# A change to a kernel

A Trainium2 kernel in raw Bass. Each change is traced through the code before it is run; then its result is given, and at the end why.

## The inputs

From the reference program:

~~~python
D_MODEL = 1024
BATCH = 1
SEQ = 512
DEPTH = 2
DEC_BATCH = 1
DEC_SEQ = 2048
PAST_LEN = 128
H_A = 6
HEAD_A = 64
A_W = H_A * HEAD_A
LORA_W = 64
LORA_A = 64
DECAY_SCALE = math.exp(-0.5)
H_B = 6
D_NOPE = 64
D_ROPE = 32
D_QK = D_NOPE + D_ROPE
D_V = 64
B_W = H_B * D_V
Q_RANK = 192
KV_RANK = 128
ROPE_THETA = 10000.0
Q_BLOCK = 128
C_GROUPS = 4
C_W = 256
C_GW = C_W // C_GROUPS
CHUNK = 128
D_MIX = A_W + B_W + C_W
CONV_W = 3
A_CONV_COLS = 3 * A_W + 2 * LORA_W + 2 * LORA_A
IN_COLS = A_CONV_COLS + A_W + Q_RANK + KV_RANK + D_ROPE + B_W + 3 * C_W
NORM_EPS = 1e-6
GN_EPS = 64e-5
kernel_name = "hybrid_rwkv7_mla_gmlp_encoder"
_drawn_inputs = setup_inputs
def setup_inputs(seed: int = 0) -> dict:
    key = jax.random.key(seed)
    ks = jax.random.split(key, 32)
    n = lambda i, shape: jax.random.normal(ks[i], shape, jnp.float32)
    D = D_MODEL
    conv_base = jnp.array([0.25, 1.0, 0.25], jnp.float32)[None, :, None]
    return {
        'x_prompt': n(0, (BATCH, SEQ, D)),
        'x_sample': n(1, (DEC_BATCH, DEC_SEQ, D)),
        'c_prompt': n(2, (BATCH, D)),
        'c_sample': n(3, (DEC_BATCH, D)),
        'norm_w': 1.0 + 0.02 * n(4, (DEPTH, D)),
        'ada_w': n(5, (DEPTH, D, 3 * D)) * (0.5 * D ** -0.5),
        'ada_b': 0.1 * n(6, (DEPTH, 3 * D)),
        'w_in': n(7, (DEPTH, D, IN_COLS)) * D ** -0.5,
        'conv_a': conv_base + 0.1 * n(8, (DEPTH, CONV_W, A_CONV_COLS)),
        'decay_w0': 0.5 * n(9, (DEPTH, 2, A_W)),
        'decay_up': n(10, (DEPTH, 2, LORA_W, A_W)) * (0.5 * LORA_W ** -0.5),
        'iclr_a0': 0.5 * n(11, (DEPTH, 2, A_W)),
        'iclr_up': n(12, (DEPTH, 2, LORA_A, A_W)) * (0.5 * LORA_A ** -0.5),
        'k_k': 0.85 + 0.05 * n(13, (DEPTH, A_W)),
        'k_a': 1.0 + 0.05 * n(14, (DEPTH, A_W)),
        'r_k': 0.1 * n(15, (DEPTH, H_A, HEAD_A)),
        'gn_w': 1.0 + 0.02 * n(16, (DEPTH, A_W)),
        'gn_b': 0.02 * n(17, (DEPTH, A_W)),
        'q_norm_w': 1.0 + 0.02 * n(18, (DEPTH, Q_RANK)),
        'w_uq': n(19, (DEPTH, Q_RANK, H_B * D_QK)) * Q_RANK ** -0.5,
        'kv_norm_w': 1.0 + 0.02 * n(20, (DEPTH, KV_RANK)),
        'w_ukv': n(21, (DEPTH, KV_RANK, H_B * (D_NOPE + D_V))) * KV_RANK ** -0.5,
        'qk_q_norm_w': 1.0 + 0.02 * n(22, (DEPTH, D_QK)),
        'qk_k_norm_w': 1.0 + 0.02 * n(23, (DEPTH, D_QK)),
        'sgu_ln_w': 1.0 + 0.02 * n(24, (DEPTH, C_W)),
        'sgu_ln_b': 0.02 * n(25, (DEPTH, C_W)),
        'w_s': n(26, (DEPTH, C_GROUPS, CHUNK, CHUNK)) * (0.5 * CHUNK ** -0.5),
        'b_s': 1.0 + 0.1 * n(27, (DEPTH, C_GROUPS, CHUNK)),
        'w_out': n(28, (DEPTH, D_MIX, D)) * D_MIX ** -0.5,
    }
def setup_inputs(seed=0):
    import zlib
    import numpy as np
    out = dict(_drawn_inputs(seed))
    spreads = {}
    factors = {'norm_w': 3.784,
     'decay_up': 3.206,
     'k_k': 200.0,
     'k_a': 3.819,
     'gn_w': 187.608,
     'gn_b': 190.743,
     'q_norm_w': 26.461,
     'w_uq': 3.477,
     'kv_norm_w': 29.683,
     'qk_q_norm_w': 29.965,
     'qk_k_norm_w': 27.729,
     'sgu_ln_w': 52.528,
     'sgu_ln_b': 48.112,
     'b_s': 12.842}
    for name, (base, spread) in spreads.items():
        noise = np.random.default_rng([zlib.crc32(name.encode()), seed]).standard_normal(out[name].shape)
        drawn = base * np.exp(spread * noise) if base else spread * noise
        out[name] = __import__('jax').numpy.asarray(drawn.astype(out[name].dtype))
    for name, factor in factors.items():
        out[name] = (out[name] * factor).astype(out[name].dtype)
    return out
~~~

## The kernel

This version passes the check below. Parts that the changes do not touch are left out, as marked.

~~~python
import itertools
import math
from contextlib import ExitStack, contextmanager
import numpy as np
import concourse.bass as bass
from concourse import mybir
F32 = mybir.dt.float32
ALU = mybir.AluOpType
ACT = mybir.ActivationFunctionType
AX = mybir.AxisListType
P = 128
D = 1024
KD = D // P
T0, T1 = 512, 2048
T = T0 + T1
# ... lines 16 to 18 left out
NT = T // P
LAYERS = 2
HA, DH = 6, 64
BA = HA * DH // P
CH = 64
NCONV = 11
# ... lines 25 to 27 left out
HB, DQK, DN, DR, DV = 6, 96, 64, 32, 64
QR, KVR = 192, 128
CW, CG, CGW = 256, 4, 64
Z_CQ, Z_CKV, Z_KR, Z_GB, Z_U, Z_V, Z_GC, WT = 0, 192, 320, 352, 736, 992, 1248, 1504
# ... lines 32 to 36 left out
K_ID, K_BD, K_MA, K_KX, K_LV, K_RST, K_HS, K_HT, K_ALL = np.cumsum(
# ... lines 38 to 41 left out
    def __init__(self, banks=8, base=0):
        self.order, self.at, self.n, self.banks, self.base = [], {}, {"act": 0, "dve": 0}, banks, base
# ... lines 44 to 66 left out
class Chain:
    def __init__(self, eng, sem):
        self.eng, self.sem, self.n = eng, sem, 0
    def link(self, ins):
        self.n += 1
        ins.then_inc(self.sem, 1)
        return self.n
    def wait(self, n=None):
        self.eng.wait_ge(self.sem, self.n if n is None else n)
def build(nc, d):
    ctx = ExitStack()
    with ctx:
        def sb(name, shape, c=ctx):
            return c.enter_context(nc.sbuf_tensor(name, shape, F32))
        ps = ctx.enter_context(nc.psum_tensor("ps", [P, 8, 512], F32))
        kc = sb("kc", [P, K_ALL])
# ... lines 83 to 86 left out
        ident = kc[:, K_ID:K_ID + P]
# ... lines 88 to 115 left out
def modulation_columns(v, ps, col, amod, summed):
    made = ps[:, BANK_M:BANK_M + 2, 0:16].rearrange("p c (b m s) -> p b s c m", b=2, s=2)
    column = lambda at: col[:, at:at + KD].rearrange("p (c m) -> p c m", c=2).unsqueeze(1).to_broadcast([P, 2, 2, 4])
    scale, shift = (amod[:, :, n, :].rearrange("p s (c m) -> p s c m", c=2) for n in range(2))
# ... lines 120 to 123 left out
def feature_projection(l, wf, wt, wt_in, cols, sg, nc, d, ps, kc, col, amod, eps, ident):
    NS, NO = 4, 4
    blocks = list(range(NFB))
    uses = Uses()
    order = []
# ... lines 129 to 146 left out
    with ExitStack() as ctx:
        def sb(name, shape):
            return ctx.enter_context(nc.sbuf_tensor(f"feat{l}_" + name, shape, F32))
# ... lines 150 to 161 left out
        with stage(nc, "x_in zeroed square_sums roots normed filled act_out dve_out edges centre tapped conv kept0 kept1 o0 o1 o2 o3 g0 g1 first0 first1 first2 first3 "
# ... lines 163 to 168 left out
            part, wf_in = (part0, part1, part2, part3, part4), (wf0, wf1, wf2, wf3, wf4)
# ... lines 170 to 253 left out
            def _(a):
# ... lines 255 to 264 left out
                def middle(g, m):
# ... lines 266 to 269 left out
                    a.activation(co[n % NO][:, 0:width(g)], z[n % NS][:, 1:1 + width(g)], ACT.Copy,
                                 scale=col[:, C_CONV + NCONV + m:C_CONV + NCONV + m + 1]).then_inc(centre, 1)
# ... lines 272 to 402 left out
def token_projection(l, wt, wt_in, nc, d, ps, kc, col, amod, eps, ident):
    NC8 = G // CH
    NB, NH = 3, 3
    HALF = (slice(0, CH), slice(CH, P))
# ... lines 407 to 415 left out
        for pair in range(2):
# ... lines 417 to 437 left out
    with ExitStack() as ctx:
        def sb(name, shape):
            return ctx.enter_context(nc.sbuf_tensor(f"prep{l}_" + name, shape, F32))
# ... lines 441 to 462 left out
        with stage(nc, "up h_in0 h_in1 h_in2 rk_in0 rk_in1 val_in low_in ga_in z_filled z_out piece_sent0 piece_sent1 piece_sent2 "
# ... lines 464 to 583 left out
            def _(a):
# ... lines 585 to 596 left out
                def powers(g, e):
                    a.wait_ge(decayed, 2 * g + e + 1)
                    at = 1 if e == 0 else 0
                    a.activation(pw[:, :, :, at:at + CH], ip[:, :, :].rearrange("p m (c t) -> p m c t", t=CH), ACT.Exp, scale=-DECAY).then_inc(inverse, 1)
                    a.activation(ip[:, :, :], ip[:, :, :], ACT.Exp, scale=DECAY).then_inc(inverse, 1)
                def blocks_out(g, e):
                    if g:
                        a.wait_ge(l_sent, 16 * 2 * TPG * g)
                    for pair in range(2):
                        u = ("L", g, e, pair, 1)
                        a.wait_ge(filled, uses.ready(u))
                        b0 = uses.bank(("L", g, e, pair, 0))
# ... lines 609 to 614 left out
                def turn(g):
                    a.wait_ge(solved, g + 1)
                    a.activation(M[:, :, :].rearrange("p c (h i) -> p c h i", h=2), Z[:, :, :].rearrange("p i (h c) -> p c h i", h=2), ACT.Copy).then_inc(turned, 1)
                def blend(g, e):
                    a.wait_ge(mixed, 2 * g + e + 1)
                    for m in range(BA):
                        a.activation(aa[:, m, :], aa[:, m, :], ACT.Identity, scale=col[:, C_KA + m:C_KA + m + 1], bias=km[:, m:m + 1]).then_inc(blended, 1)
                a.wait_ge(ready, 1)
                for g in range(NG):
# ... lines 624 to 627 left out
                    for b in range(BA):
                        a.activation(kk[:, b, :], rk_in[g % 2][:, BA + b, :], ACT.Copy, scale=col[:, C_KK + b:C_KK + b + 1]).then_inc(keys, 1)
                    a.wait_ge(keys, BA * (g + 1))
                    a.activation(tmp[:, :, :], kk[:, :, :], ACT.Square).then_inc(squares, 1)
# ... lines 632 to 637 left out
                    a.activation(norm[:, :], ps[0:HA, uses.bank(("norm", g, 0)), :], ACT.Sqrt).then_inc(act_out, 2)
# ... lines 639 to 673 left out
            def _(pe):
# ... lines 675 to 695 left out
                def blocks(g, e):
                    pe.wait_ge(scaled_out, 2 * g + e + 1)
                    for pair in range(2):
                        bank_free(("L", g, e, pair, 0))
                        bank_free(("L", g, e, pair, 1))
                        b0 = uses.bank(("L", g, e, pair, 0))
# ... lines 702 to 712 left out
                for g in range(NG):
# ... lines 714 to 735 left out
                    for m in range(BA):
                        u = ("inv", g, m)
                        pe.matmul(bank_free(u), kc[0:HA, K_HT + m * P:K_HT + (m + 1) * P], norm[:, :], start=True, stop=True).then_inc(filled, 1)
# ... lines 739 to 755 left out
            def _(v):
# ... lines 757 to 801 left out
                def solve(g):
                    v.wait_ge(m_in, 16 * 2 * (g + 1))
                    if g:
                        v.wait_ge(x_sent, 16 * 2 * g)
                        v.wait_ge(turned, g)
# ... lines 807 to 826 left out
                for m in range(BA):
                    v.tensor_scalar(rkb[:, m, :], kc[:, K_BD:K_BD + P], col[:, C_RK + m:C_RK + m + 1], None, ALU.mult).then_inc(ready, 1)
# ... lines 829 to 859 left out
def rwkv_scan(l, nc, d, ps, kc, col, amod, eps, ident):
    NH2 = 2 * HB
    HALF = (slice(0, CH), slice(CH, P))
    ROWS, BLOCKS = 16 * 6, 16 * 10
    B_L, B_KV, B_OUT = 1, 2, (0, 3)
# ... lines 865 to 871 left out
    def applied(q):
        return [("U0", q), ("W1", q)]
    def step(q):
        nxt = q + 1
        more = nxt < NT
# ... lines 877 to 912 stand in the diff
        src = [sb(f"src{n}", [P, 2, BA, 10, CH]) for n in range(3)]
        pend = [sb(f"pend{n}", [P, 2, BA, 2]) for n in range(3)]
        pends = [sb(f"pends{n}", [P, 2, 2, BA]) for n in range(2)]
        tok = [sb(f"tok{n}", [P, 2, BA, 4, P]) for n in range(2)]
        mats = [sb(f"mats{n}", [P, HA, 2, 4, CH]) for n in range(2)]
# ... lines 918 to 924 stand in the diff
        w1 = sb("w1", [P, 2, 2, BA, CH])
        o1 = sb("o1", [P, 2, HA, CH])
        S = [sb(f"S{n}", [P, 2, BA, CH]) for n in range(4)]
        out = [sb(f"out{n}", [P, 2, HA * DH]) for n in range(2)]
        wuq = sb("wuq", [P, 2, HB * DQK])
        wkv = sb("wkv", [P, HB * (DN + DV)])
        wr = sb("wr", [P, 2, 2, DR])
        tw = sb("tw", [P, 2, 2, HB, DR])
        zb = sb("zb", [P, 2, Z_GB])
        rope = sb("rope", [P, 2, 2 * DR])
# ... lines 935 to 947 stand in the diff
                       "o_sent0 o_sent1 chain va_sent qk_sent c_sums c_roots rope_keys squared tables weighted summed roots rotated") as (
                block, zeroed, loaded, rows_in0, rows_in1, rows_in2, blocks_in0, blocks_in1, z_in0, z_in1, filled, act_out, dve_out, spread, masked, pend_m,
                o_sent0, o_sent1, chain, va_sent, qk_sent, c_sums, c_roots, rope_keys, squared, tables, weighted, summed, roots, rotated):
            rows_in, blocks_in = (rows_in0, rows_in1, rows_in2), (blocks_in0, blocks_in1)
            z_in = (z_in0, z_in1)
            o_sent = (o_sent0, o_sent1)
            emptied = {"act": act_out, "dve": dve_out}
            def wait_for(eng, *label):
                name, n = emptied_by[label]
                eng.wait_ge(emptied[name], n)
            def wait_pe(eng, *label):
                eng.wait_ge(filled, at[label] + 1)
            @block.sync
            def _(sp):
# ... lines 962 to 970 left out
                def load_blocks(q):
                    for s in range(2):
                        for p in range(2):
                            e = p ^ s
                            t0 = tile(q, e) * P + CH * p
                            for kind in range(2):
                                rows = ((kind * 2 + e) * NG + t0 // G) * BA * (G // SUB)
                                blocks = d["xi"][rows:rows + BA * (G // SUB), :].rearrange("(q n) (i c) -> (n i) q c", q=BA, i=SUB)
                                sp.dma_start(xc[q % 2][HALF[p], kind, s, :].rearrange("p (q c) -> p q c", q=BA), blocks[t0 % G:t0 % G + CH, :, :]).then_inc(blocks_in[q % 2], 16)
                    for e in range(2):
                        sp.dma_start(pend[q % 3][:, e, :, :], d["pe"][e * BA * P:(e + 1) * BA * P, tile(q, e) * 2:tile(q, e) * 2 + 2].rearrange("(m p) t -> p m t", p=P)).then_inc(blocks_in[q % 2], 16)
                def load_z(q):
                    rows = slice(q * P, (q + 1) * P)
                    sp.dma_start(zb[:, q % 2, :], d["zt"][rows, 0:Z_GB]).then_inc(z_in[q % 2], 16)
# ... lines 985 to 994 stand in the diff
                    for s in range(2):
                        for p in range(2):
                            e = p ^ s
                            row = e * T + tile(q, e) * P + CH * p
                            sp.dma_start(d["oa"][row:row + CH, :], out[q % 2][HALF[p], s, :]).then_inc(o_sent[q % 2], 16)
# ... lines 1000 to 1004 left out
                for side in range(2):
                    w0 = R_QKW + side * DQK + DN
                    sp.dma_start(wr[:, 0, side, :], d["rows"][l:l + 1, w0:w0 + DR].to_broadcast([P, DR])).then_inc(loaded, 16)
# ... lines 1008 to 1010 left out
                for q in range(NT):
                    if q + 2 < NT:
                        if q:
                            wait_pe(sp, "R", q - 1, 1)
                            sp.wait_ge(pend_m, q)
                        else:
                            wait_pe(sp, "A", 0, BA - 1)
                        sp.wait_ge(spread, 4 * q + 4)
# ... lines 1019 to 1029 stand in the diff
                sp.wait_ge(qk_sent, 16 * NT)
            @block.gpsimd
            def _(p):
                def spread_blocks(q):
# ... lines 1034 to 1036 left out
                    for kind, tensor in ((1, XT), (0, X)):
                        for s in range(2):
                            at_mask = K_KX + (2 * kind + s) * CH
                            mask = kc[:, at_mask:at_mask + CH].rearrange("p (n c) -> p n c", c=SUB).unsqueeze(1).to_broadcast([P, HA, CH // SUB, SUB])
# ... lines 1041 to 1052 stand in the diff
                        wait_for(p, "S", q - 2, 1)
                    for s in range(2):
                        for e in range(2):
                            last = p.tensor_copy(pends[q % 2][:, s, e, :], pend[q % 3][:, e, :, s ^ e])
                    last.then_inc(pend_m, 1)
                def weighted_tables(q):
                    p.wait_ge(z_in[q % 2], 32 * (q // 2 + 1))
                    if q:
                        p.wait_ge(rotated, q)
# ... lines 1062 to 1070 left out
                def head_roots(q):
                    p.wait_ge(summed, q + 1)
                    p.tensor_scalar(sn[:, 1, :], sn[:, 0, :], 1e-6, None, ALU.add).then_inc(roots, 1)
                    p.wait_ge(roots, 2 * q + 1)
                    p.tensor_tensor(sn[:, 0, :], sn[:, 1, :], eps[:, 0:1].to_broadcast([P, NH2]), ALU.pow).then_inc(roots, 1)
# ... lines 1076 to 1080 left out
                turned = wr[:, 0, :, :].rearrange("p s (x f) -> p s x f", x=2)
                signed = wr[:, 1, :, :].rearrange("p s (x f) -> p s x f", x=2)
                p.tensor_scalar(signed[:, :, 0, :], turned[:, :, 1, :], -1.0, None, ALU.mult).then_inc(weighted, 1)
                p.tensor_copy(signed[:, :, 1, :], turned[:, :, 0, :]).then_inc(weighted, 1)
# ... lines 1085 to 1098 stand in the diff
                        a.wait_ge(c_sums, q)
                    a.activation(csq[:, 0:QR], zb[:, q % 2, 0:QR], ACT.Square, scale=QR ** -0.5, accum_out=ss[:, 0, q % 2, 0:1])
                    a.activation(csq[:, QR:], zb[:, q % 2, QR:QR + KVR], ACT.Square, scale=KVR ** -0.5,
                                 accum_out=ss[:, 0, q % 2, 1:2]).then_inc(c_sums, 1)
                a.wait_ge(zeroed, 3)
                c_squares(0)
                for u in order:
# ... lines 1106 to 1110 left out
                    if name == "T":
                        (m,) = rest
                        if q >= 2:
                            wait_pe(a, "O", q - 2)
                        a.activation(tok[q % 2][:, :, m, :, :].rearrange("p e k t -> p e (k t)"), pair(u, 512), ACT.Copy).then_inc(act_out, 1)
                    elif name == "Y":
                        (s,) = rest
                        a.activation(Y[s][:, :, :].rearrange("p h i -> p (h i)"), b1[:, 0:HA * CH], ACT.Copy).then_inc(act_out, 1)
                    elif name == "KV":
                        if q >= 2:
                            wait_pe(a, "U0", q - 2)
                        a.activation(kv[q % 2][:, :, :, :].rearrange("p s h i -> p s (h i)"), pair(u, HA * CH), ACT.Copy).then_inc(act_out, 1)
                    elif name == "U0":
                        if q:
                            wait_for(a, "U", q - 1, 1)
                        a.activation(u0[:, :, :, :].rearrange("p s h i -> p s (h i)"), pair(u, HA * CH), ACT.Copy, scale=-1.0).then_inc(act_out, 1)
                    elif name == "W1":
                        if q:
                            wait_pe(a, "U", q - 1, 1)
                        a.activation(w1[:, :, :, :, :].rearrange("p c e m i -> p c (e m i)"), pair(u, HA * CH), ACT.Copy, scale=-1.0).then_inc(act_out, 1)
                    elif name == "R":
                        (s,) = rest
# ... lines 1133 to 1140 stand in the diff
                        else:
                            a.wait_ge(zeroed, 3)
                        a.activation(cT[:, 0, :], b1[:, 0:P], ACT.Copy, scale=col[:, C_QN:C_QN + 1])
                        a.activation(cT[0:QR - P, 1, :], b1[0:QR - P, P:2 * P], ACT.Copy, scale=col[0:QR - P, C_QN + 1:C_QN + 2])
                        a.activation(cT[:, 2, :], b1[:, 2 * P:3 * P], ACT.Copy, scale=col[:, C_KVN:C_KVN + 1]).then_inc(act_out, 1)
                    elif name == "QKV":
# ... lines 1147 to 1155 stand in the diff
                                a.wait_ge(va_sent, 16 * q)
# ... lines 1157 to 1169 stand in the diff
            def _(v):
                ch = Chain(v, chain)
                v.memset(S[0][:, :, :, :], 0.0).then_inc(zeroed, 1)
# ... lines 1173 to 1190 stand in the diff
                    v.tensor_tensor(rt[:, 0, :, :], part, sides(0), ALU.mult)
                    ch.link(v.tensor_tensor(rt[:, 1, :, :].rearrange("p h (x f) -> p h x f", x=2), turned,
                                            sides(1).rearrange("p h (x f) -> p h x f", x=2), ALU.mult))
                    ch.wait()
                    v.tensor_tensor(part, rt[:, 0, :, :], rt[:, 1, :, :], ALU.add).then_inc(rotated, 1)
                for u in order:
# ... lines 1197 to 1201 left out
                    if name == "A":
                        (m,) = rest
                        if q >= 2:
                            wait_pe(v, "O", q - 2)
                        v.tensor_tensor(mats[q % 2][:, m:HA:BA, :, :, :].rearrange("p o s k i -> p o (s k i)"), pair(u, 512),
                                        kc[:, K_MA:K_MA + 512].unsqueeze(1).to_broadcast([P, 2, 512]), ALU.mult).then_inc(dve_out, 1)
                    elif name == "XT":
# ... lines 1209 to 1211 left out
                        v.tensor_tensor(x, x, b[:, 0:HA * CH], ALU.subtract).then_inc(dve_out, 1)
# ... lines 1213 to 1220 left out
                    elif name == "S":
                        (s,) = rest
                        n = 2 * q + s
                        old, new = (S[k % 4][:, :, :, :] for k in (n, n + 1))
                        if n:
                            wait_for(v, "S", (n - 1) // 2, (n - 1) % 2)
# ... lines 1227 to 1233 stand in the diff
                                                 pends[q % 2][:, s, :, :].rearrange("p e m -> p (e m)").unsqueeze(2).to_broadcast([P, HA, CH]), ALU.mult)
                        if reset:
                            ch.link(scaled)
                            ch.wait()
# ... lines 1238 to 1240 left out
                    elif name == "O":
                        if q >= 2:
                            v.wait_ge(o_sent[q % 2], 64 * (q // 2))
                        wait_for(v, "R", q, 1)
                        for s in range(2):
                            last = v.tensor_tensor(out[q % 2][:, s, :].rearrange("p (m o i) -> p o m i", o=2, i=CH),
# ... lines 1247 to 1269 stand in the diff
                    x, t, mt = src[q % 3], tok[q % 2], mats[q % 2]
                    if name == "T":
                        (m,) = rest
                        if m == 0:
# ... lines 1274 to 1277 left out
                    elif name == "A":
                        (m,) = rest
                        for kind in (2, 3):
                            for e in range(2):
                                for p in range(2):
                                    first, step_ = (0, kind - 1) if p == 0 else (kind - 1, 4 - kind)
                                    first += 4 * (p ^ e)
                                    for o in range(2):
                                        blocks = ps[HALF[p ^ (kind - 2)], b0 + o, :].rearrange("p (b i) -> p b i", i=CH)[:, first:first + step_ + 1:step_, :]
# ... lines 1287 to 1297 stand in the diff
                        for h in range(HA):
                            for p in range(2):
                                last = pe.matmul(b[HALF[p], h * CH:(h + 1) * CH], Y[s][HALF[p], h, :], XT[q % 2][HALF[p], s, h, :], start=True, stop=True)
                    elif name == "KV":
                        wait_for(pe, "A", q, BA - 1)
                        wait_for(pe, "T", q, BA - 1)
# ... lines 1304 to 1307 left out
                    elif name == "U0":
                        for s in range(2):
                            wait_for(pe, "XT", q, s)
                        wait_for(pe, "KV", q)
# ... lines 1312 to 1322 left out
                    elif name in ("U", "R"):
                        (s,) = rest
                        n = 2 * q + s
                        if n:
                            wait_for(pe, "S", (n - 1) // 2, (n - 1) % 2)
                        if name == "U":
                            wait_for(pe, "W1", q)
                        for m in range(BA):
                            for e in range(2):
                                p = s ^ e
                                for o in range(2):
                                    w = w1[HALF[o], p, e, m, :] if name == "U" else x[HALF[o], e, m, 6 * p + slot_of(1, p), :]
                                    last = pe.matmul(ps[HALF[p], b0 + o, m * CH:(m + 1) * CH], w, S[n % 4][HALF[o], e, m, :], start=True, stop=True)
                    elif name == "S":
                        (s,) = rest
                        wait_for(pe, "U", q, s)
                        for m in range(BA):
# ... lines 1340 to 1346 stand in the diff
                            for h, (o, m) in enumerate(heads):
                                for p in range(2):
                                    last = pe.matmul(ps[HALF[p], b0 + s, h * CH:(h + 1) * CH], mt[:, h, s, B_OUT[p], :], t[:, p ^ s, m, p, HALF[o]], start=True, stop=True)
                    elif name == "C":
                        pe.wait_ge(z_in[q % 2], 32 * (q // 2 + 1))
# ... lines 1352 to 1354 left out
                    elif name == "QKV":
                        (n,) = rest
                        wait_for(pe, "C", q)
                        pe.wait_ge(loaded, 64)
                        for k in range(2):
                            b = ps[:, b0 + k, :]
                            if n == 0:
                                w = slice(k * 3 * DQK, (k + 1) * 3 * DQK)
                                pe.matmul(b[:, 0:3 * DQK], cT[:, 0, :], wuq[:, 0, w], start=True, stop=False)
                                last = pe.matmul(b[:, 0:3 * DQK], cT[:, 1, :], wuq[:, 1, w], start=False, stop=True)
                            else:
                                last = pe.matmul(b[:, 0:3 * P], cT[:, 2, :], wkv[:, k * 3 * P:(k + 1) * 3 * P], start=True, stop=True)
                    elif name == "QK":
# ... lines 1368 to 1374 stand in the diff
    NSLOT = 1 + T1 // P
    GROUPS = 1 + T1 // G
    KB1 = T1 // P
    slots = [(h, s) for h in range(HB) for s in range(NSLOT)]
    NS = len(slots)
# ... lines 1380 to 1407 left out
    with ExitStack() as ctx:
        def sb(name, shape):
            return ctx.enter_context(nc.sbuf_tensor(f"att{l}_" + name, shape, F32))
# ... lines 1411 to 1433 left out
        with stage(nc, "in0 in1 first_in v_in0 v_in1 scored maxed exps turned act_t dve_t summed o_out o_turned normed sent0 sent1 zeroed chain") as (
# ... lines 1435 to 1437 left out
            def _(sp):
                def load_qk(h, c0, c1, sem):
                    b = h % 2
                    sp.dma_start(Qs[b][:, c0:c1], d["qkt"][h * DQK:(h + 1) * DQK, c0:c1]).then_inc(sem, 16)
                    sp.dma_start(Ks[b][:, c0:c1], d["qkt"][(HB + h) * DQK:(HB + h + 1) * DQK, c0:c1]).then_inc(sem, 16)
# ... lines 1443 to 1452 left out
                sp.dma_start(ln[:, :, :].rearrange("p a n -> p (a n)"), d["rows"][l:l + 1, R_LNW:R_LNW + 2 * CW].to_broadcast([P, 2 * CW])).then_inc(late_in, 16)
# ... lines 1454 to 1462 left out
                sp.wait_ge(sent0, 16 * ((HB + 1) // 2))
                sp.wait_ge(sent1, 16 * (HB // 2))
            @block.tensor
            def _(pe):
# ... lines 1467 to 1478 left out
                def turn(n, x):
# ... lines 1480 to 1485 left out
                    last.then_inc(turned, 1)
# ... lines 1487 to 1509 left out
                for n in range(len(due) + 1):
# ... lines 1511 to 1513 left out
                    turns = 1 <= n <= NS
# ... lines 1515 to 1528 left out
            def _(a):
                def exponentials(n, half):
                    h, s = slots[n]
                    g = group_of(n) % GROUPS
                    if half == 0:
                        a.wait_ge(maxed, n + 1)
                        if n >= 2:
                            a.wait_ge(turned, 4 * (n - 1))
# ... lines 1537 to 1544 left out
                def turned_out(n, x):
# ... lines 1546 to 1548 left out
                    a.wait_ge(turned, 4 * n + x + 1)
                    a.activation(evict_target(n, x), bank(BANK_T), ACT.Copy).then_inc(act_t, 1)
                for n in range(len(due)):
                    turns = 1 <= n <= NS
# ... lines 1553 to 1568 left out
            def _(v):
# ... lines 1570 to 1585 left out
                def turned_out(n, x):
# ... lines 1587 to 1589 left out
                    v.wait_ge(turned, 4 * n + x + 1)
                    v.tensor_copy(evict_target(n, x), bank(BANK_T + 1)).then_inc(dve_t, 1)
                def normalise(g):
# ... lines 1593 to 1605 left out
                    v.tensor_tensor(outs[h % 2][:, TPG * k:TPG * (k + 1), :], halves[:, :, :],
                                    rec[:, 1, :].unsqueeze(2).to_broadcast([P, TPG, DV]), ALU.mult).then_inc(normed, 1)
                for n in range(len(due) + 1):
                    turns = 1 <= n <= NS
# ... lines 1610 to 1617 left out
def out_projection(l, late, late_in, cols, sg, nc, d, ps, kc, col, amod, eps, ident):
    ZW = WT - Z_GB
    U_, V_, GC_ = Z_U - Z_GB, Z_V - Z_GB, Z_GC - Z_GB
# ... lines 1621 to 1623 left out
    order = []
# ... lines 1625 to 1634 left out
    with ExitStack() as ctx:
        def sb(name, shape):
            return ctx.enter_context(nc.sbuf_tensor(f"fin{l}_" + name, shape, F32))
# ... lines 1638 to 1650 left out
        more = l + 1 < LAYERS
# ... lines 1652 to 1654 left out
        with stage(nc, "in0 in1 in2 in3 rest0 rest1 rest2 rest3 gate_in gates silu yb_s filled act_out dve_out stats rsv lnd yc_s cent squared vars rsn ya_s added chain sent0 sent1 sent2 sent3 "
# ... lines 1656 to 1659 left out
            arrived, rest, sent = (in0, in1, in2, in3), (rest0, rest1, rest2, rest3), (sent0, sent1, sent2, sent3)
            ada_in = (a0, a1, a2, a3, a4, a5, a6, a7)
            emptied = {"act": act_out, "dve": dve_out}
            def wait_for(eng, label):
                name, n = uses.emptied(label)
                eng.wait_ge(emptied[name], n)
# ... lines 1666 to 1668 left out
            def _(sp):
                def load(n):
# ... lines 1671 to 1673 left out
                    sp.dma_start(oa[b][:, 1, :], d["oa"][T + n * P:T + (n + 1) * P, :]).then_inc(arrived[b], 16)
# ... lines 1675 to 1701 left out
            def _(a):
                def turned_out(u):
                    name, n = u
                    b0, nb = (3, 3) if name == "yb" else (6, 2)
# ... lines 1706 to 1822 left out
            def _(pe):
# ... lines 1824 to 1833 left out
                for u in order:
# ... lines 1835 to 1860 left out
                    else:
                        turn, first, nb, ready = {"yb": (ob[j], 0, 3, yb_s), "ya": (oa[j][:, 0, :], 0, 3, ya_s), "yc": (z[j], V_, 2, yc_s)}[name]
# ... lines 1863 to 1893 left out
def kernel(**i):
# ... lines 1895 to 1897 left out
    L = LAYERS
# ... lines 1899 to 1937 left out
~~~

## The check

Each version is built for the chip and then run in the instruction-level simulator with its race detector on. The run must end, and the outputs must be finite and agree with the reference within bounds. A version can fail by a data race, a semaphore race, a deadlock, NaN or inf, wrong values, a read of memory that it has not written, or a refusal by the build. The simulator fills memory that was never written with NaN and refuses most reads of bytes that still belong to an earlier tile.

## Change 1, to the kernel above

~~~diff
--- before.py
+++ after.py
@@ -877,36 +877,34 @@
         T = [[("T", nxt, m)] if more else [] for m in range(BA)]
         A = [[("A", nxt, m)] if more else [] for m in range(BA)]
         ys, xts = solve(nxt) if more else ([], [])
-        out = [("U", q, 0), ("R", q, 0)] + T[0] + T[1] + [("S", q, 0)] + T[2] + A[0]
-        out += [("U", q, 1)] + A[1] + [("R", q, 1)] + ([("S", q, 1)] if more else []) + A[2]
-        out += [("O", q)]
+        turn = [[("QK", q - 1, n)] if q else [] for n in range(2)]
+        out = [("U", q, 0), ("R", q, 0)] + T[0] + T[1] + [("S", q, 0)] + T[2] + [("U", q, 1)] + A[0] + A[1]
+        out += [("R", q, 1)] + turn[0] + ([("S", q, 1)] if more else []) + A[2] + turn[1] + [("O", q)]
         if more:
-            out += [("C", nxt), ("KV", nxt)]
-        out += ys + [("QK", q, 0)] + xts + [("QK", q, 1)]
-        if more:
-            out += [("QKV", nxt, 0)] + applied(nxt) + [("QKV", nxt, 1)]
+            out += [("C", nxt), ("KV", nxt)] + ys + xts + [("QKV", nxt, 0)] + applied(nxt) + [("QKV", nxt, 1)]
         return out
     last_q = NT - 1
     order = [("C", 0)] + [("T", 0, m) for m in range(BA)] + [("A", 0, m) for m in range(BA)] + [("KV", 0)]
     order += solve(0)[0] + solve(0)[1] + [("QKV", 0, 0)] + applied(0) + [("QKV", 0, 1)]
     for q in range(NT):
         order += step(q)
+    order += [("QK", last_q, 0), ("QK", last_q, 1)]
     by_act = ("T", "Y", "KV", "U0", "W1", "R", "C", "QKV", "QK")
-    singles = ("Y", "XT")
+    singles = ("Y", "XT", "S", "C")
     at, emptied_by, bank_of, bank_before = {}, {}, {}, {}
-    counts, users, turns = {"act": 0, "dve": 0}, {}, [0, 0]
+    counts, user, used_at = {"act": 0, "dve": 0}, [None] * 8, [-1] * 8
     for n, u in enumerate(order):
         eng = "act" if u[0] in by_act else "dve"
         counts[eng] += 1
         at[u], emptied_by[u] = n, (eng, counts[eng])
         if u[0] in singles:
-            b = turns[0] % 2
-            turns[0] += 1
+            banks = [min(range(8), key=lambda b: used_at[b])]
         else:
-            b = 2 + 2 * (turns[1] % 3)
-            turns[1] += 1
-        bank_of[u], bank_before[u] = b, users.get(b)
-        users[b] = u
+            b = min(range(0, 8, 2), key=lambda b: max(used_at[b:b + 2]))
+            banks = [b, b + 1]
+        bank_of[u], bank_before[u] = banks[0], [user[b] for b in banks if user[b] is not None]
+        for b in banks:
+            user[b], used_at[b] = u, n
     with ExitStack() as ctx:
         def sb(name, shape):
             return ctx.enter_context(nc.sbuf_tensor(f"scan{l}_" + name, shape, F32))
@@ -918,7 +916,7 @@
         X = [sb(f"X{n}", [P, 2, HA, CH]) for n in range(2)]
         XT = [sb(f"XT{n}", [P, 2, HA, CH]) for n in range(2)]
         Y = [sb(f"Y{s}", [P, HA, CH]) for s in range(2)]
-        LT = [sb(f"LT{s}", [P, HA, CH]) for s in range(2)]
+        LT = sb("LT", [P, 2, HA, CH])
         xc = [sb(f"xc{n}", [P, 2, 2, HA * SUB]) for n in range(2)]
         kv = [sb(f"kv{n}", [P, 2, HA, CH]) for n in range(2)]
         u0 = sb("u0", [P, 2, HA, CH])
@@ -935,13 +933,13 @@
         ss = sb("ss", [P, 2, 2, 2])
         csq = sb("csq", [P, QR + KVR])
         cT = sb("cT", [P, 3, P])
-        qk = sb("qk", [P, NH2, DQK])
+        qks = [sb(f"qk{n}", [P, NH2, DQK]) for n in range(2)]
         sn = sb("sn", [P, 2, NH2])
         va = sb("va", [P, HB, DV + 1])
-        work = sb("work", [P, NH2 * P])
-        sq = work[:, 0:NH2 * DQK].rearrange("p (h f) -> p h f", f=DQK)
+        work = sb("work", [P, NH2 * DQK])
+        qT = sb("qT", [DQK, NH2, P])
+        sq = work[:, :].rearrange("p (h f) -> p h f", f=DQK)
         rt = work[:, 0:2 * NH2 * DR].rearrange("p (n h f) -> p n h f", n=2, h=NH2)
-        qT = work[0:DQK, :].rearrange("p (h t) -> p h t", t=P)
         def pair(u, n):
             return ps[:, bank_of[u]:bank_of[u] + 2, 0:n]
         with stage(nc, "zeroed loaded rows_in0 rows_in1 rows_in2 blocks_in0 blocks_in1 z_in0 z_in1 filled act_out dve_out spread masked pend_m "
@@ -985,10 +983,9 @@
                     sp.dma_start(rope[:, q % 2, :], d["rope"][rows, :]).then_inc(z_in[q % 2], 16)
                 def store_keys(q):
                     wait_for(sp, "QK", q, 1)
-                    sp.dma_start(d["qkt"].rearrange("(h f) t -> f h t", f=DQK)[:, :, q * P:(q + 1) * P], qT).then_inc(qk_sent, 16)
+                    sp.dma_start(d["qkt"].rearrange("(h f) t -> f h t", f=DQK)[:, :, q * P:(q + 1) * P], qT[:, :, :]).then_inc(qk_sent, 16)
                 def store_values(q):
                     wait_for(sp, "QKV", q, 1)
-                    sp.wait_ge(squared, q + 1)
                     sp.dma_start(d["va"][q * P:(q + 1) * P, :], va[:, :, :].rearrange("p h c -> p (h c)")).then_inc(va_sent, 16)
                 def store_out(q):
                     wait_for(sp, "O", q)
@@ -1019,11 +1016,13 @@
                         load_rows(q + 2)
                         load_blocks(q + 2)
                     store_values(q)
-                    if q + 2 < NT:
-                        sp.wait_ge(rotated, q + 1)
-                        load_z(q + 2)
+                    if q:
+                        store_keys(q - 1)
+                        if q + 1 < NT:
+                            sp.wait_ge(rotated, q)
+                            load_z(q + 1)
                     store_out(q)
-                    store_keys(q)
+                store_keys(last_q)
                 sp.wait_ge(o_sent0, 64 * (NT // 2))
                 sp.wait_ge(o_sent1, 64 * (NT // 2))
                 sp.wait_ge(va_sent, 16 * NT)
@@ -1041,12 +1040,12 @@
                             block_ = xc[q % 2][:, kind, s, :].rearrange("p (h c) -> p h c", c=SUB).unsqueeze(2).to_broadcast([P, HA, CH // SUB, SUB])
                             p.tensor_tensor(tensor[q % 2][:, s, :, :].rearrange("p h (n c) -> p h n c", c=SUB), block_, mask, ALU.mult).then_inc(spread, 1)
                 def between_blocks(q):
-                    wait_for(p, "A", q, BA - 1)
-                    for s in range(2):
-                        if q:
-                            wait_pe(p, "Y", q - 1, s)
-                        p.tensor_tensor(LT[s][:, :, :], mats[q % 2][:, :, s, B_L, :],
-                                        kc[:, K_LV:K_LV + CH].unsqueeze(1).to_broadcast([P, HA, CH]), ALU.mult).then_inc(masked, 1)
+                    for m in range(BA):
+                        wait_for(p, "A", q, m)
+                        if q and m == 0:
+                            wait_pe(p, "Y", q - 1, 1)
+                        p.tensor_tensor(LT[:, :, m:HA:BA, :].rearrange("p s o i -> p o s i"), mats[q % 2][:, m:HA:BA, :, B_L, :],
+                                        kc[:, K_LV:K_LV + CH].unsqueeze(1).unsqueeze(1).to_broadcast([P, 2, 2, CH]), ALU.mult).then_inc(masked, 1)
                 def order_pend(q):
                     p.wait_ge(blocks_in[q % 2], BLOCKS * (q // 2 + 1))
                     if q >= 2:
@@ -1085,14 +1084,20 @@
                 p.wait_ge(weighted, 2)
                 for q in range(NT):
                     weighted_tables(q)
-                    head_roots(q)
                     if q + 1 < NT:
                         order_pend(q + 1)
                         spread_blocks(q + 1)
                         latent_roots(q + 1)
                         between_blocks(q + 1)
+                    head_roots(q)
             @block.scalar
             def _(a):
+                def head_squares(q):
+                    a.wait_ge(rope_keys, q + 1)
+                    wait_for(a, "QKV", q, 1)
+                    if q:
+                        a.wait_ge(rotated, q)
+                    a.activation(sq, qks[q % 2][:, :, :], ACT.Square, scale=DQK ** -0.5).then_inc(squared, 1)
                 def c_squares(q):
                     a.wait_ge(z_in[q % 2], 32 * (q // 2 + 1))
                     if q:
@@ -1133,8 +1138,10 @@
                         if q:
                             wait_for(a, "O", q - 1)
                         a.activation(o1[:, s, :, :].rearrange("p (o m) i -> p o (m i)", o=2), pair(u, BA * CH), ACT.Copy).then_inc(act_out, 1)
-                        if s == 1 and q + 1 < NT:
-                            c_squares(q + 1)
+                        if s == 1:
+                            head_squares(q)
+                            if q + 1 < NT:
+                                c_squares(q + 1)
                     elif name == "C":
                         if q:
                             wait_pe(a, "QKV", q - 1, 1)
@@ -1147,9 +1154,10 @@
                         (n,) = rest
                         a.wait_ge(c_roots, 2 * q + 2)
                         rq, rkv = ss[:, 0, q % 2, 0:1], ss[:, 0, q % 2, 1:2]
+                        qk = qks[q % 2]
                         if n == 0:
-                            if q:
-                                wait_pe(a, "QK", q - 1, 1)
+                            if q >= 2:
+                                wait_pe(a, "QK", q - 2, 1)
                             a.activation(qk[:, 0:HB, :].rearrange("p (n h) f -> p n (h f)", n=2), pair(u, 3 * DQK), ACT.Copy, scale=rq).then_inc(act_out, 1)
                         else:
                             if q:
@@ -1157,13 +1165,10 @@
                             b = pair(u, 3 * P).rearrange("p n (h f) -> p n h f", f=P)
                             a.activation(va[:, :, 0:DV].rearrange("p (n h) f -> p n h f", n=2), b[:, :, :, DN:P], ACT.Copy, scale=rkv)
                             a.activation(qk[:, HB:NH2, 0:DN].rearrange("p (n h) f -> p n h f", n=2), b[:, :, :, 0:DN], ACT.Copy, scale=rkv).then_inc(act_out, 1)
-                            a.wait_ge(rope_keys, q + 1)
-                            wait_for(a, "QKV", q, 1)
-                            if q:
-                                a.wait_ge(qk_sent, 16 * q)
-                            a.activation(sq, qk[:, :, :], ACT.Square, scale=DQK ** -0.5).then_inc(squared, 1)
                     elif name == "QK":
                         (n,) = rest
+                        if n == 0 and q:
+                            a.wait_ge(qk_sent, 16 * q)
                         a.activation(qT[:, HB * n:HB * (n + 1), :].rearrange("p (k h) t -> p k (h t)", k=2), pair(u, 3 * P)[0:DQK, :, :], ACT.Copy,
                                      scale=col[0:DQK, C_QKW + n:C_QKW + n + 1]).then_inc(act_out, 1)
             @block.vector
@@ -1173,18 +1178,20 @@
                 v.memset(cT[:, :, :], 0.0).then_inc(zeroed, 1)
                 v.memset(va[:, :, :], 1.0).then_inc(zeroed, 1)
                 def shared_keys(q):
-                    if q:
-                        wait_pe(v, "QK", q - 1, 1)
-                    v.tensor_copy(qk[:, HB:NH2, DN:DQK], zb[:, q % 2, Z_KR:Z_KR + DR].unsqueeze(1).to_broadcast([P, HB, DR])).then_inc(rope_keys, 1)
+                    v.wait_ge(z_in[q % 2], 32 * (q // 2 + 1))
+                    if q >= 2:
+                        wait_pe(v, "QK", q - 2, 1)
+                    v.tensor_copy(qks[q % 2][:, HB:NH2, DN:DQK], zb[:, q % 2, Z_KR:Z_KR + DR].unsqueeze(1).to_broadcast([P, HB, DR])).then_inc(rope_keys, 1)
                 def head_sums(q):
                     v.wait_ge(squared, q + 1)
                     v.tensor_reduce(sn[:, 0, :], sq, AX.X, ALU.add).then_inc(summed, 1)
-                part = qk[:, :, DN:DQK]
-                turned = part.rearrange("p h (x f) -> p h x f", x=2)[:, :, ::-1, :]
                 def scale_heads(q):
                     v.wait_ge(roots, 2 * q + 2)
+                    qk = qks[q % 2]
                     ch.link(v.tensor_tensor(qk[:, :, :], qk[:, :, :], sn[:, 0, :].unsqueeze(2).to_broadcast([P, NH2, DQK]), ALU.mult))
                 def rotate(q):
+                    part = qks[q % 2][:, :, DN:DQK]
+                    turned = part.rearrange("p h (x f) -> p h x f", x=2)[:, :, ::-1, :]
                     v.wait_ge(tables, q + 1)
                     ch.wait()
                     sides = lambda n: tw[:, n, :, :, :].rearrange("p s h f -> p (s h) f")
@@ -1227,7 +1234,7 @@
                         else:
                             v.wait_ge(zeroed, 3)
                         v.wait_ge(pend_m, q + 1)
-                        ch.link(v.tensor_tensor(new.rearrange("p e m i -> p e (m i)"), pair(u, BA * CH), old.rearrange("p e m i -> p e (m i)"), ALU.add))
+                        ch.link(v.tensor_tensor(new.rearrange("p e m i -> p (e m i)"), b[:, 0:HA * CH], old.rearrange("p e m i -> p (e m i)"), ALU.add))
                         ch.wait()
                         reset = [e for e in range(2) if s and fresh(q + 1, e)]
                         scaled = v.tensor_tensor(new.rearrange("p e m i -> p (e m) i"), new.rearrange("p e m i -> p (e m) i"),
@@ -1247,23 +1254,26 @@
                                                    ps[:, bank_of[u] + s, 0:HA * CH].rearrange("p (o m i) -> p o m i", o=2, i=CH),
                                                    o1[:, s, :, :].rearrange("p (o m) i -> p o m i", o=2), ALU.add)
                         last.then_inc(dve_out, 1)
-                    if name == "U" and rest == [0]:
-                        head_sums(q)
+                    if u == ("U", last_q, 1):
+                        head_sums(last_q)
                     if name == "A" and q and rest == [2]:
-                        scale_heads(q - 1)
+                        head_sums(q - 1)
+                    if name == "O" and q < last_q:
+                        shared_keys(q + 1)
+                        scale_heads(q)
+                    if name == "XT" and rest == [1] and q:
                         rotate(q - 1)
-                    if u == ("U", last_q, 1):
+                    if u == ("O", last_q):
                         scale_heads(last_q)
                         rotate(last_q)
-                    if name == "XT" and rest == [1]:
-                        shared_keys(q)
+                    if u == ("XT", 0, 1):
+                        shared_keys(0)
             @block.tensor
             def _(pe):
                 pe.wait_ge(zeroed, 3)
                 for u in order:
                     name, q, *rest = u
-                    f = bank_before[u]
-                    if f:
+                    for f in bank_before[u]:
                         wait_for(pe, *f)
                     b0 = bank_of[u]
                     b = ps[:, b0, :]
@@ -1287,11 +1297,11 @@
                                         last = pe.matmul(blocks, x[HALF[o], e, m, 6 * p + slot_of(kind, p), :], x[HALF[o], e, m, 6 * p:6 * p + 4:3, :], start=True, stop=True)
                     elif name == "Y":
                         (s,) = rest
-                        pe.wait_ge(masked, 2 * q + s + 1)
+                        pe.wait_ge(masked, BA * (q + 1))
                         pe.wait_ge(spread, 4 * (q + 1))
                         for h in range(HA):
                             for p in range(2):
-                                last = pe.matmul(b[HALF[p], h * CH:(h + 1) * CH], LT[s][HALF[p], h, :], X[q % 2][HALF[p], s, h, :], start=True, stop=True)
+                                last = pe.matmul(b[HALF[p], h * CH:(h + 1) * CH], LT[HALF[p], s, h, :], X[q % 2][HALF[p], s, h, :], start=True, stop=True)
                     elif name == "XT":
                         (s,) = rest
                         wait_for(pe, "Y", q, s)
@@ -1340,7 +1350,7 @@
                             for e in range(2):
                                 p = s ^ e
                                 for o in range(2):
-                                    last = pe.matmul(ps[HALF[o], b0 + e, m * CH:(m + 1) * CH], t[:, e, m, 2 + p, HALF[o]], t[:, e, m, p, HALF[o]], start=True, stop=True)
+                                    last = pe.matmul(ps[HALF[o], b0, (BA * e + m) * CH:(BA * e + m + 1) * CH], t[:, e, m, 2 + p, HALF[o]], t[:, e, m, p, HALF[o]], start=True, stop=True)
                     elif name == "O":
                         wait_for(pe, "U", q, 1)
                         for s in range(2):
@@ -1368,7 +1378,7 @@
                         (n,) = rest
                         pe.wait_ge(rotated, q + 1)
                         for h in range(HB):
-                            last = pe.transpose(ps[0:DQK, b0 + h // 3, (h % 3) * P:(h % 3 + 1) * P], qk[:, HB * n + h, :], ident)
+                            last = pe.transpose(ps[0:DQK, b0 + h // 3, (h % 3) * P:(h % 3 + 1) * P], qks[q % 2][:, HB * n + h, :], ident)
                     last.then_inc(filled, 1)
 def mla_attention(l, late, late_in, nc, d, ps, kc, col, amod, eps, ident):
     SCALE = DQK ** -0.5
~~~

### Trace

1. The diff, hunk by hunk.
- `step`/`order`: QK(q-1,0) now follows R(q,1), QK(q-1,1) follows A(q+1,2), and the last QK pair goes at the end. S and C become single-bank. Banks are given least-recently-used over 8, and `bank_before` is a list.
- Buffers: `LT` is one tensor, `qks` has two slots, and `qT` is separate from `work`.
- SP: `store_keys(q - 1)` and then `load_z(q + 1)` run in iteration q. `store_values` drops its `squared` wait.
- Pool: `between_blocks` goes per m, and `head_roots(q)` moves to the end of the iteration.
- ACT: `head_squares` is called at R(q,1) before `c_squares(q + 1)`. QK waits `qk_sent`, and QKV waits for QK(q-2,1).
- DVE: head_sums, scale_heads, rotate and shared_keys are moved.
- PE: waits are a loop, Y waits `BA * (q + 1)`, S writes one bank, and QK reads `qks[q % 2]`.

2. Banks. Can a single-bank user share a bank with a live pair? A pair takes b and b+1 and records both in `user` and `used_at`. Every later user collects the previous users of its own banks, and PE runs `for f in bank_before[u]: wait_for(pe, *f)`. A single on bank 3 therefore waits for the pair that held 2 and 3. S writes columns `(BA * e + m) * CH`, at most 6*64 = 384 of 512, and DVE reads `b[:, 0:HA * CH]`, the same 384 in the same (e, m, i) order. C is read by ACT at columns 0 to 384 of one bank. The groups opened in a bank are finished with start and stop before the next, so the cleared bits cost nothing.

3. `LT`. Pool writes heads m and m+3 for both s after A(q,m), giving output [128,2,2,64] against mask [P,2,2,64]. The overwrite is held by `wait_pe(p, "Y", q - 1, 1)` at m=0. PE waits for 3(q+1) increments, and Pool makes three per tile. All operands are SBUF, which GpSimd may use. The counts agree.

4. `work`. ACT writes `sq` for q after `rotated` >= q, so the `rt` reads of q-1 are over. DVE reads `sq` in head_sums(q) and writes `rt` only in rotate(q), after the roots round trip through Pool. `qT` no longer overlaps it.

5. `qks`. Slot q%2 is rewritten by QKV(q,0) and by shared_keys(q), both behind PE's QK(q-2,1). QKV(q,1) follows QKV(q,0) on ACT. head_squares(q) waits `rope_keys` q+1 and QKV(q,1). scale_heads(q) comes after `roots` 2q+2. PE's QK(q) waits `rotated` q+1. The buffer is covered.

6. `store_values` without `squared`. The old square waited for QKV(q,1) itself, which is the increment SP still waits for. ScalarE is a strict FIFO, and the `va` copy stands before the counted copy, so no cover is lost.

7. Step 0 by hand. ACT: R(0,1), head_squares(0) (`rope_keys` 1 from XT(0,1)), then c_squares(1), which needs `z_in[1]` >= 32. The initial loads are left out. The removed loop began with `load_z(2)` at q=0 and the new one begins with `load_z(2)` at q=1, so both versions need tiles 0 and 1 loaded beforehand. DVE: A(1,2), head_sums(0), O(0), shared_keys(1), then scale_heads(0), which waits `roots` 2. Pool reaches head_roots(0) after latent_roots(1) (fed by c_squares(1)) and between_blocks(1) (fed by A(1,2)). All of these come earlier than the waiting instruction on their own engines. XT(1,1) then gives rotate(0) and `rotated` 1. Step 0 completes.

8. Step 1. Does tile 2's z arrive? The order has R(1,1), QK(0,0), S(1,1), A(2,2), QK(0,1), O(1). QK is in `by_act`. On ACT the sequence is the R(1,1) copy, head_squares(1), c_squares(2), QK(0,0), QK(0,1). c_squares(2) opens with `a.wait_ge(z_in[q % 2], 32 * (q // 2 + 1))`, that is `z_in[0]` >= 64. `load_z(0)` supplied 32 (the zb and rope transfers, 16 each), and the other 32 come from `load_z(2)`.

9. SP, iteration q=1: load tile 3's rows and blocks, `store_values(1)`, then `store_keys(0)`, and only then `sp.wait_ge(rotated, 1)` and `load_z(2)`. `store_keys(0)` begins with `wait_for(sp, "QK", 0, 1)`, the `act_out` count of QK(0,1). Each counted ACT eviction adds one, so that count needs QK(0,1)'s own copy, which stands behind c_squares(2) in ACT's program.

10. Is the circle closed? ACT waits in c_squares(2) for `z_in[0]` = 64, SP has not issued `load_z(2)` because it waits for QK(0,1), and QK(0,1) is behind ACT's wait. Could an unseen initial load supply tile 2? `zb` has only slots q % 2, so tile 2 would overwrite tile 0 before use, and the loop would load it again. The removed code's q=0 load of tile 2 also rules this out. The old order had QK(q,1) and `load_z(q + 2)` independent, with load_z ahead of store_keys. The new one puts store_keys in front. No other statement increments `z_in`.

11. The others follow. Pool stalls in latent_roots(2) for `c_sums`, DVE stalls at scale_heads(1) or earlier, and PE stops on banks or on `rotated`. The same circle would recur for every q from 1 to NT-2.

12. Weighing. Banks, `LT`, `work`, `qks` and `va` showed no unordered access in the printed lines. The circle between SP and ACT at q=1 does not depend on timing, and is met in the first layer's scan before any output is complete. The forecast is a hang.

Verdict before the run: it deadlocks (chance of passing: 4 in 100).

### Result

The version deadlocked.

~~~text
DeadlockException: Deadlock detected!
simulate(): machine quiescent with 7 timeline(s) still parked — deadlock:
  Core 0: SP waits for ACT, ACT waits for SP.
  Core 0: SP is stuck at I-5815 (DMACopy, kernel.py:986): act_out_98 (Sem200) is 29 and must be >= 31. ACT I-7067 (Activation, kernel.py:1172) would add 1, but comes 3 instructions after I-7063, where ACT is stuck; 270 more instructions would add to it.
  Core 0: ACT is stuck at I-7063 (EventSemaphore, just before kernel.py:1105): z_in0_95 (Sem197) is 32 and must be >= 64. SP I-5817 (DMACopy, kernel.py:982) would add 16, but comes 1 instruction after I-5815, where SP is stuck; 17 more instructions would add to it.
  Core 0: DVE is stuck at I-8151 (EventSemaphore, just before kernel.py:1253): filled_97 (Sem199) is 53 and must be >= 54. PE I-9924 (Matmult, kernel.py:1359) would add 1, but comes 24 instructions after I-9900, where PE is stuck; 445 more instructions would add to it.
  Core 0: PL is stuck at I-6418 (TensorScalarPtr, kernel.py:1067): c_sums_108 (Sem210) is 2 and must be >= 3. ACT I-7065 (Activation, kernel.py:1106) would add 1, but comes 2 instructions after I-7063, where ACT is stuck; 17 more instructions would add to it.
  Core 0: PE is stuck at I-9900 (EventSemaphore, just before kernel.py:1359): act_out_98 (Sem200) is 29 and must be >= 30. ACT I-7067 (Activation, kernel.py:1172) would add 1, but comes 3 instructions after I-7063, where ACT is stuck; 270 more instructions would add to it.
~~~

## Trying a fix

Step 10 found it. I-5815 is `store_keys(0)`, waiting for `act_out` 31, QK(0,1)'s copy; I-7063 is `c_squares(2)`, waiting for `z_in0` 64. I-5817 belongs to `load_z(2)`, behind I-5815. The repair puts `load_z` first, keeping its `rotated` wait.

~~~diff
--- before.py
+++ after.py
@@ -1018,8 +1018,8 @@
                     store_values(q)
                     if q:
-                        store_keys(q - 1)
                         if q + 1 < NT:
                             sp.wait_ge(rotated, q)
                             load_z(q + 1)
+                        store_keys(q - 1)
                     store_out(q)
                 store_keys(last_q)
~~~

At q=1 the wait `rotated` 1 is met at XT(1,1), before R(1,1), so `load_z(2)` no longer needs QK(0,1). That same wait still orders the readers of tile 0's `zb` slot before the overwrite. QK(1,0) needs `store_keys(0)`, which now waits only for ACT work of step 1. The last step, with head_sums at U(last_q,1), also traces through. The remaining risk is a race in left-out lines that the hang hid. Chance of passing: 88 in 100.

The patched version passed the check.

The pass confirms that the order of load and store on SP was the fault; the patched version was not run on a chip. The patch cures it and keeps the rest of the change. It adds no wait: PE's QK(q-1,0) already needs `rotated` q, so `store_keys(q - 1)` gains no new dependence. Calling `c_squares(q + 1)` after ACT's QK(q-1,1) copy would likely do too. That the left-out lines hide no race was a guess, which the pass bears out.

## Why change 1 failed

The deciding rule comes from the code: each engine meets its waits in program order, so a load queued behind a store inherits the store's wait. Before the change SP issued `load_z(q + 2)` ahead of `store_out(q)` and `store_keys(q)`. A chip would likely hang too (not run). The Trainium skill's page "Debugging Trainium Hangs" names unsatisfiable semaphore waits as a usual cause of hangs.

The trace in hindsight. The forecast was right, and steps 8 to 10 decided it. Step 10 inferred that no unseen initial load supplies tile 2. The message settles it: `z_in0` stands at 32, and exactly 18 increments remain, two for each even tile from 2 to 18. Step 11 left DVE and PE open. Both stop at O(1), DVE on `filled` 54 and PE on `act_out` 30, likely for a bank still held by QK(0,0). Pool's place in `latent_roots(2)` is likely, since that body is left out. Steps 2 to 6 found no race, and the patched version passed with those lines unchanged.

To carry over. When a wait comes to stand ahead of a load in one engine's program, or the increment that such a wait needs is deferred, check whether the engine that must satisfy the wait first waits for that load, directly or through other engines.
